# A change to a kernel

A Trainium2 kernel in raw Bass. Each change is traced through the code before it is run; then its result is given, and at the end why.

## The inputs

From the reference program:

~~~python
D_MODEL = 1024
BATCH = 1
SEQ = 256
DEPTH = 2
DEC_BATCH = 8
DEC_SEQ = 4
PAST_LEN = 1024
PAGE_SIZE = 128
N_EVEN = (DEPTH + 1) // 2
N_ODD = DEPTH // 2
H_A = 8
D_A = 64
Q_BLOCK = 128
MIX_A = H_A * D_A
H_B = 4
DK_B = 128
DV_B = 128
CONV_W = 4
DELTA_CHUNK = 64
CONV_DIM = H_B * (2 * DK_B + DV_B)
MIX_B = H_B * DV_B
MIX_EVEN = MIX_A + MIX_B
EVEN_WIDTHS = (MIX_A, MIX_A, MIX_A, H_A, CONV_DIM, H_B, H_B, MIX_B)
EVEN_PROJ = MIX_A * 3 + H_A + CONV_DIM + 2 * H_B + MIX_B
D_C = 2 * D_MODEL
H_C = 8
GD_C = D_C // H_C
CHUNK_C = 128
N_GROUPS = 4
EXPERTS_PER_GROUP = 8
N_EXPERTS = N_GROUPS * EXPERTS_PER_GROUP
TOP_K_INNER = 2
D_EXPERT = 256
EPS = 1e-6
kernel_name = 'fox_deltanet_gmlp_hmoe_step'
~~~

The reference program's inputs, by name, type and shape:

~~~text
x_prompt: float32 [1, 256, 1024]
x_sample: float32 [8, 4, 1024]
cache_k: float32 [1, 80, 128, 8, 64]
cache_v: float32 [1, 80, 128, 8, 64]
cache_logf: float32 [1, 80, 128, 8]
state_delta: float32 [1, 8, 4, 128, 128]
state_conv: float32 [1, 8, 3, 1536]
page_table: int32 [8, 8]
norm_mix: float32 [2, 1024]
norm_ffn: float32 [2, 1024]
norm_final: float32 [1024]
w_in_even: float32 [1, 1024, 3600]
w_out_even: float32 [1, 1024, 1024]
fox_forget_bias: float32 [1, 8]
dn_conv_w: float32 [1, 4, 1536]
dn_a_log: float32 [1, 4]
dn_dt_bias: float32 [1, 4]
dn_norm_w: float32 [1, 128]
w_in_odd: float32 [1, 1024, 4096]
gm_ln_w: float32 [1, 2048]
gm_ln_b: float32 [1, 2048]
gm_spatial_w: float32 [1, 8, 128, 128]
gm_spatial_b: float32 [1, 8, 128]
w_out_odd: float32 [1, 2048, 1024]
moe_router_group: float32 [2, 1024, 4]
moe_router_expert: float32 [2, 1024, 32]
moe_w_gate: float32 [2, 32, 1024, 256]
moe_w_up: float32 [2, 32, 1024, 256]
moe_w_down: float32 [2, 32, 256, 1024]
~~~

## The kernel

This version passes the check below. Parts that the changes do not touch are left out, as marked.

~~~python
from contextlib import ExitStack
import concourse.bass as bass
from concourse import mybir
F32 = mybir.dt.float32
I32 = mybir.dt.int32
ALU = mybir.AluOpType
ACT = mybir.ActivationFunctionType
AX = mybir.AxisListType
P = 128
D = 1024
KD = D // P
TP, NB, QS = 256, 8, 4
# ... lines 13 to 18 left out
NPAGE, PG = 8, 128
# ... lines 20 to 25 left out
NG, EG = 4, 8
NE = NG * EG
DE = 256
FT = DE // P
EC = 32
CS = 2 * EC
QE = P // EC
# ... lines 33 to 36 left out
NQ = NE // QE
# ... lines 38 to 40 left out
MSLOTS, RSLOTS = 3 * QE, 18
UNIT = 2048
EVEN_UNITS, ODD_UNITS, MOE_UNITS = 18, 24, MSLOTS * NQ
X_TURN = 2
X_EXPERT = QE * X_TURN + QE - 1
SWAPPABLE = QE * X_TURN
DC = 2048
NU = DC // P
HC = 8
SEMS = """x_loaded small_loaded rest_loaded pagetab_loaded ss_done rms_done h_ready hT_ps hT_dve hT_act
 first_ps fz_copied   fz_ln
 proj_ps proj_done w_used kv_ps kv_copied    cs27 cst_done cw_done
  conv_raw conv_done
 pa_s_ps pa_max pa_exp pa_p pa_pt_ps pa_pt pa_o_ps pa_o
 kpage_free vpage_free kt_ps kt_act kt_dve ks_done bias_pages sa_s_ps sa_max sa_exp sa_pt_ps sa_pt sa_o_ps sa_o
 s0_loaded dl_sq dl_ss_ps dl_rms dl_qk dl_tok_ps dl_tok dl_R_ps dl_eR dl_cols_ps dl_cols dl_dt dl_dtx dl_kk_ps dl_kk
 dl_mt dl_u_ps dl_u dl_t_ps dl_t dl_scaled dl_w_ps dl_w dl_qdec   dl_s_ps dl_s
 dl_o_ps dl_o dl_osq dl_oss_ps dl_orms dl_mixed dl_vexp dl_su_ps dl_su dl_st_out
  x_new ws_loaded ws_ps ws_done   gm_v_ps gm_v gm_u_ps gm_u gm_sum gm_sq
 gm_m_ps gm_m gm_t_ps gm_t gm_o_ps rl_ps rl_sb rt_e4x rt_exp2 rt_oh rank_ps flag_ready meta_rdy
 p_rdy p_chain pw_rdy spb_ps spb_act spb_dve g_ps xgd xga gu_ps silu act t_ps at_ev dn_ps y_ev o_ps xadd
 hot_ps hot_act hot_dve wd_half dn_half_ps
 rr_done  out_misc dve_chain act_chain pool_chain """.split()
class Named(dict):
    __getattr__ = dict.__getitem__
def build(nc, t):
    ctx = ExitStack()
    with ctx:
        def sb(name, shape, dt=F32):
            return ctx.enter_context(nc.sbuf_tensor(name, shape, dt))
        s = Named({n: ctx.enter_context(nc.semaphore(n)) for n in SEMS})
        s_w = [ctx.enter_context(nc.semaphore(f"w_slot{i}")) for i in range(RSLOTS)]
# ... lines 73 to 79 left out
        ring = arena[:, 0:RSLOTS * UNIT].rearrange("p (s n) -> p s n", s=RSLOTS)
        work = arena[:, SLOTS * UNIT:]
        vquad = ring[:, 0:SLOTS, :].rearrange("p (q b) (j c) -> p q b j c", b=4, j=4)
# ... lines 83 to 92 left out
        esr = sb("esr", [P, NE])
        osel = sb("osel", [P, EC + 1])
        fold = sb("fold", [P, 16])
        rev = sb("rev", [P, NE])
# ... lines 97 to 99 left out
        wr = sb("wr", [P, 2, KD, NG + NE])
        ptab = sb("ptab", [1, NB * NPAGE], I32)
        flag = sb("flag", [1, 2], I32)
        perm = sb("perm", [1, NE], I32)
# ... lines 104 to 211 left out
        av = wk(M + 3072, 2, DE)
# ... lines 213 to 220 left out
        nfw = ring[:, 12, 0:D]
# ... lines 222 to 227 left out
        hot_y, hot_sg = cst[:, 0:QC], cst[:, QC:QC + DE // QE]
# ... lines 229 to 244 left out
        oh12, moved = (rt[:, :, o:o + 2 * NE].rearrange("p t (a e) -> p t a e", a=2) for o in (148, 84))
# ... lines 246 to 253 left out
        WG, WU, WD = t["moe_w_gate"], t["moe_w_up"], t["moe_w_down"]
# ... lines 255 to 258 left out
        def kview(u):
            return ring[:, u % SLOTS, :].rearrange("p (k c) -> p k c", k=KD)
        def cview(u):
            return ring[:, u % SLOTS, :].rearrange("p (c d) -> p c d", c=2)
        def oslot(j):
            return j % SLOTS
        def oview(j):
            return ring[:, oslot(j), :].rearrange("p (c d) -> p c d", c=2)
        RL = MOE_UNITS // MSLOTS
        SEQ = [("unit", u) for u in range(MOE_UNITS)]
        in_slot = [[w for p, w in enumerate(SEQ) if p % RSLOTS == sl] for sl in range(RSLOTS)]
        def place(what):
            sl = SEQ.index(what) % RSLOTS
            return sl, in_slot[sl].index(what)
        def moe_slot(r, u):
            return place(("unit", u))[0] if isinstance(r, int) else u % MSLOTS
        def slot_loads(sl, layer):
            own = len(in_slot[sl]) + ((ROUNDS - 1) * RL if sl < MSLOTS else 0)
            if sl >= SLOTS:
                return layer * own
            return len(range(sl, EVEN_UNITS, SLOTS)) + layer * (own + ODD_UNITS // SLOTS)
        def wait_even(eng, u):
            eng.wait_ge(s_w[u % SLOTS], 16 * (u // SLOTS + 1))
        def wait_odd(eng, j):
            eng.wait_ge(s_w[oslot(j)], 16 * (slot_loads(oslot(j), 1) - ODD_UNITS // SLOTS + j // SLOTS + 1))
        def wait_first(eng, layer, what):
            sl, i = place(what)
            eng.wait_ge(s_w[sl], 16 * (slot_loads(sl, layer) + i + 1))
        def wait_moe(eng, layer, r, u):
            if isinstance(r, int):
                wait_first(eng, layer, ("unit", u))
            else:
                sl = u % MSLOTS
                eng.wait_ge(s_w[sl], 16 * (slot_loads(sl, layer) + len(in_slot[sl]) - RL + u // MSLOTS + 1) + r * (16 * RL))
        def more(eng, layer):
            eng.wait_ge(s.flag_ready, layer + 1)
            return eng.value_load(flag[0:1, layer:layer + 1], min_val=0, max_val=1)
# ... lines 296 to 347 left out
        def out_bank(q, j, first):
            return (5, 6, 7, 0, 1)[j] if first and q == NQ - 2 else row_bank(j)
        block = ctx.enter_context(nc.Block())
        @block.sync
        def _(sp):
            for i, (r0, n) in enumerate(TOK):
                src = t["x_prompt"][0, r0:r0 + n, :] if i < 2 else t["x_sample"].rearrange("b q d -> (b q) d")
                sp.dma_start(x[0:n, i, :], src).then_inc(s.x_loaded, 16)
# ... lines 356 to 364 left out
            for dst, src in small:
                sp.dma_start(dst, src).then_inc(s.small_loaded, 16)
            def load(sl, src):
                sp.dma_start(ring[:, sl, :].rearrange("p (a b) -> p a b", a=src.shape[1]) if len(src.shape) == 3
                             else ring[:, sl, :], src).then_inc(s_w[sl], 16)
            def even_used(u):
                if u < 14:
                    sp.wait_ge(s.proj_ps, 2 * (u + 1))
                elif u < 17:
# ... lines 374 to 376 left out
            def odd_used(j):
                if j < 8:
                    sp.wait_ge(s.gm_v_ps, v_no("s0" if j < 4 else "s1"))
                elif j < 16:
                    sp.wait_ge(s.gm_u_ps, u_no("s0" if j < 12 else "s1" if j < 14 else (3, 1)))
                elif j < 23:
# ... lines 383 to 385 left out
            def place_of(u):
                q, j = u // MSLOTS, u % MSLOTS
                return QE * q + (j // 2 if j < 2 * QE else j - 2 * QE)
            def moe_load(layer, r, u, which=None):
                j = u % MSLOTS
                e = place_of(u)
                m = (WG, WU, WD)[j % 2 if j < 2 * QE else 2]
                w = m[layer, e:e + 1] if which is None else m[layer, bass.ds(which, 1)]
                load(moe_slot(r, u), w.rearrange("e (p k) f -> p (e k f)", p=P))
            def down_half(layer, u, which, hf):
                sl, cs = moe_slot(0, u), slice(512 * hf, 512 * (hf + 1))
# ... lines 397 to 402 stand in the diff
                if j < 2 * QE:
                    sp.wait_ge(s.gu_ps, past(layer, 0, NQ, q + 1))
                else:
                    sp.wait_ge(s.dn_ps, past(layer, 0, NQ, q + 1))
                if place_of(old) == X_EXPERT:
                    sp.wait_ge(s.hot_ps, 4 * layer + (2 if j < 2 * QE else 3))
            def round_free(layer, r, u):
                q, j = u // MSLOTS, u % MSLOTS
# ... lines 411 to 414 left out
            def first_loads(layer):
                for u in range(RSLOTS, MOE_UNITS):
                    if u == MSLOTS * X_TURN:
                        sp.wait_ge(s.flag_ready, layer + 1)
                    which = None
# ... lines 420 to 428 stand in the diff
            def odd_load(j):
                load(oslot(j), odd_src[j])
            def odd_first(r):
                sp.wait_ge(s.gu_ps, past(0, r, NQ, NQ))
                for j in (0, 1, 6, 7):
# ... lines 434 to 446 left out
            for l in range(2):
                rest.append((wr[:, l, :, 0:NG], t["moe_router_group"][l].rearrange("(p k) g -> p k g", k=KD)))
                rest.append((wr[:, l, :, NG:NG + NE], t["moe_router_expert"][l].rearrange("(p k) g -> p k g", k=KD)))
            assert len(rest) == REST
            for dst, src in rest:
                sp.dma_start(dst, src).then_inc(s.rest_loaded, 16)
            for u in range(SLOTS, 14):
                even_used(u - SLOTS)
                load(u % SLOTS, even_src[u])
            sp.wait_ge(s.pagetab_loaded, 16)
            ck = t["cache_k"][0]
            pages = {}
            def page_no(t, bl):
                n = (4 * (t // NPAGE) + bl) * NPAGE + t % NPAGE
                return sp.value_load(ptab[0:1, n:n + 1], min_val=0, max_val=ck.shape[0] - 1)
            def k_batch(t):
                if t == 2:
                    sp.wait_ge(s.conv_raw, NCT)
                    sp.wait_ge(s.cs27, 2)
                elif t == 3:
                    sp.wait_ge(s.dl_ss_ps, 1)
                elif t > 3:
                    sp.wait_ge(s.kt_ps, 4 * (t - 4) + 4)
                for bl in range(4):
                    page = pages[t, bl] if (t, bl) in pages else page_no(t, bl)
                    sp.dma_start(kbuf[t % 4][bl:P:4].rearrange("p j c -> p (j c)"), ck[bass.ds(page, 1)]
# ... lines 473 to 479 left out
            sp.wait_ge(s.vpage_free, 64)
            for u in range(14, EVEN_UNITS):
                load(u % SLOTS, even_src[u])
            sp.wait_ge(s.sa_o, 6)
            sp.wait_ge(s.pa_o, HA)
            sp.dma_start(S0[:, :, :], t["state_delta"][0].rearrange("b h k v -> k (b h) v")).then_inc(s.s0_loaded, 16)
            for layer in range(2):
# ... lines 487 to 499 left out
                with sp.If(more(sp, layer) > 0):
                    with sp.Fori(1, ROUNDS) as r:
                        for u in range(MOE_UNITS):
# ... lines 503 to 508 left out
                with sp.Else():
                    for sl in range(MSLOTS):
                        wait_first(sp, layer, in_slot[sl][-1])
                        sp.sem_inc(s_w[sl], 16 * (ROUNDS - 1) * RL)
# ... lines 513 to 521 left out
            for j, i in enumerate(ROWS_FIRST):
                r0, m = TOK[i]
                sp.wait_ge(s.h_ready, rows_no(4) + j + 1)
# ... lines 525 to 529 left out
        def _(pool):
            nonlocal consts_made, ident_made
            n = [0]
            def ch(ins):
                n[0] += 1
                ins.then_inc(s.pool_chain, 1)
                pool.wait_ge(s.pool_chain, n[0])
            def sel(ap, pattern, base, cm, fill=0.0, op=ALU.is_ge):
                ch(nc.gpsimd.affine_select(out=ap, in_=ap, compare_op=op, fill=fill, base=base,
                                           pattern=pattern, channel_multiplier=cm))
            pool.dma_start(ptab[:, :], t["page_table"].rearrange("(o b) n -> o (b n)", o=1)).then_inc(s.pagetab_loaded, 16)
            ch(nc.gpsimd.memset(ident[:, :], 0.0))
            sel(ident[:, :], [[-1, P]], 0, 1, 1.0, ALU.not_equal)
            ident_made = n[0]
            ch(nc.gpsimd.memset(cum[:, :], 1.0))
            sel(ut, [[1, P]], 0, -1)
            ch(nc.gpsimd.memset(osel[:, :], 0.0))
            ch(nc.gpsimd.memset(osel[:, 1:2], 1.0))
            ch(nc.gpsimd.memset(negS[:, :], 0.0))
# ... lines 549 to 576 left out
            ch(nc.gpsimd.iota(turn_of[:, :], pattern=[[-QE * ECODE, NQ]], base=0, channel_multiplier=0,
                              allow_small_or_imprecise_dtypes=True))
            ch(nc.gpsimd.iota(esr[:, :], pattern=[[ECODE, NE]], base=-1, channel_multiplier=0,
                              allow_small_or_imprecise_dtypes=True))
            nc.gpsimd.iota(rev[:, :], pattern=[[-1, NE]], base=NE, channel_multiplier=0,
                           allow_small_or_imprecise_dtypes=True).then_inc(s.pool_chain, 1)
            n[0] += 1
            consts_made = n[0]
            pool.wait_ge(s.pagetab_loaded, 16)
            cl = t["cache_logf"][0]
            for grp in range(2):
                with pool.Fori(0, 4) as bl:
                    for pg in range(NPAGE):
                        page = pool.value_load(ptab[0:1, bass.ds(bl * NPAGE + (grp * 32 + pg), 1)], min_val=0,
                                               max_val=cl.shape[0] - 1)
                        pool.dma_start(lfp[:, grp, pg, bass.ds(bl * 8, 8)],
                                       cl[bass.ds(page, 1)].rearrange("a r h -> r (a h)")).then_inc(s.bias_pages, 16)
            pool.wait_ge(s.rest_loaded, 16 * REST)
            for l in range(2):
                nc.gpsimd.tensor_tensor(wr[:, l], wr[:, l],
                                        bc(nw[:, 2 * l + 1, :].rearrange("p (k o) -> p k o", o=1), [P, KD, NG + NE]),
                                        ALU.mult).then_inc(s.pool_chain, 1)
            cvp = t["cache_v"][0]
            pool.wait_ge(s.proj_ps, 28)
            pages = {}
            def page_no(grp, qd, bl, gi):
                n = (4 * grp + bl) * NPAGE + 4 * qd + gi
                return pool.value_load(ptab[0:1, n:n + 1], min_val=0, max_val=cvp.shape[0] - 1)
            def v_load(grp, qd):
                for bl in range(4):
                    for gi in range(4):
                        page = pages[qd, bl, gi] if grp else page_no(grp, qd, bl, gi)
                        pool.dma_start(vquad[gi:P:4, qd, bl].rearrange("p j c -> p (j c)"),
                                       cvp[bass.ds(page, 1)].rearrange("a (p j) h d -> (a p) (j h d)", j=4))\
# ... lines 611 to 617 left out
            pool.wait_ge(s.vpage_free, 16)
            v_load(1, 0)
            pool.wait_ge(s.vpage_free, 32)
# ... lines 621 to 625 left out
        def _(pe):
            mm = nc.tensor.matmul
            tr = nc.tensor.transpose
            def hT_copied(n, k):
                pe.wait_ge((s.hT_dve, s.hT_act)[k % 2], 4 * n + k // 2 + 1)
            def transpose_k(n, k, tiles=ROWS_FIRST):
# ... lines 632 to 635 left out
                if 1 in tiles:
                    last.then_inc(s.hT_ps, 1)
            def transpose_tile(src, j, late=()):
                for k in range(KD):
# ... lines 640 to 644 left out
                    if j == 2:
                        last.then_inc(s.hT_ps, 1)
# ... lines 647 to 679 left out
            for j in range(3):
                pe.wait_ge(s.h_ready, j + 1)
                transpose_tile(htok, j)
            def small():
                pe.wait_ge(s.pool_chain, consts_made)
                pe.wait_ge(s.small_loaded, 16 * SMALL)
# ... lines 686 to 754 left out
            def past_sums(grp):
                if grp == 0:
                    pe.wait_ge(s.ks_done, 1)
                for half in range(2):
                    for before in range(2):
                        for g in range(4):
# ... lines 761 to 765 left out
                            elif pg:
# ... lines 767 to 815 left out
            def k_transpose(n):
# ... lines 817 to 819 left out
                if kt_before(n) >= 0:
                    pe.wait_ge((s.kt_act, s.kt_dve)[kt_before(n) % 2], kt_before(n) // 2 + 1)
                for c in range(NPAIR):
                    last = tr(ps[:, kt_bank(n), P * c:P * (c + 1)], kbuf[t % 4][:, n % 4, P * c:P * (c + 1)], ident[:, :])
                last.then_inc(s.kt_ps, 1)
            def page_cols(pg):
                return ps[:, pg // 4, :].rearrange("p (j g a) -> p g j a", g=4, j=4)[:, pg % 4]
            def k_scores(t):
                grp, pg = t // NPAGE, t % NPAGE
                pe.wait_ge(s.kt_act, 2 * t + 2)
                pe.wait_ge(s.kt_dve, 2 * t + 2)
# ... lines 831 to 835 left out
                last.then_inc(s.kpage_free, 1)
            def past_bias(grp):
                pe.wait_ge(s.ks_done, grp + 2)
                if grp:
                    pe.wait_ge(s.sa_exp, 3)
# ... lines 841 to 848 left out
            def delta_rows(j):
# ... lines 850 to 852 left out
                elif j >= 2:
# ... lines 854 to 879 left out
            def k_scores_own(grp):
# ... lines 881 to 884 left out
                last.then_inc(s.sa_s_ps, 1)
            def weights_turned(grp, js):
                for j in js:
                    if j % 4 == 0:
                        pe.wait_ge(s.sa_exp, 3 * grp + j // 4 + 1)
# ... lines 890 to 893 left out
                if 8 in js:
                    last.then_inc(s.sa_pt_ps, 1)
            def values(grp):
                for qd in range(2):
                    pe.wait_ge(s_v[qd], 256 * (grp + 1))
                    for j in range(4):
                        for bl in range(4):
                            mm(ps[32 * bl:32 * bl + 32, 7, :], sPT[:, 4 * qd + j, 32 * bl:32 * bl + 32],
                               vquad[:, qd, bl, j], start=qd == 0 and j == 0, stop=False, skip_group_check=True)\
                                .then_inc(s.vpage_free, 1)
# ... lines 904 to 906 left out
                last.then_inc(s.sa_o_ps, 1)
            def outputs_turned(grp):
                pe.wait_ge(s.sa_o, 3 * grp + 1)
                for c in range(NPAIR):
                    last = tr(ps[:, 5, P * c:P * (c + 1)], sO[:, P * c:P * (c + 1)], ident[:, :])
                last.then_inc(s.sa_o_ps, 1)
            pe.wait_ge(s.dl_qk, 8)
            for grp in range(2):
                for n in range(36 * grp, 32 * grp + 32):
                    if n == 4:
                        past_bias(0)
                    if n == 38:
                        pe.wait_ge(s.sa_o, 3)
# ... lines 920 to 924 left out
                if grp == 0:
                    k_transpose(32)
                    k_transpose(33)
                    pe.wait_ge(s.kt_act, 16)
                    pe.wait_ge(s.kt_dve, 16)
# ... lines 930 to 932 left out
                    pe.wait_ge(s.sa_pt, 1)
# ... lines 934 to 936 left out
                else:
                    delta_rows(0)
                    delta_rows(1)
                    pe.wait_ge(s.kt_act, 32)
                    pe.wait_ge(s.kt_dve, 32)
# ... lines 942 to 944 left out
                    pe.wait_ge(s.sa_pt, 2)
# ... lines 946 to 955 left out
            pe.wait_ge(s.sa_o, 6)
# ... lines 957 to 1017 left out
            def o_sample(h):
                o, hs = ps[:, 6 + h % 2, TP:T], slice(TS * h, TS * (h + 1))
# ... lines 1020 to 1032 left out
            def state_change(j):
# ... lines 1034 to 1036 left out
                hs = slice(TS * h, TS * (h + 1))
# ... lines 1038 to 1063 left out
            def moe(layer, n):
# ... lines 1065 to 1080 left out
                rk = ps[:, 4, 0:3 * NE].rearrange("p (t e) -> p t e", t=3)
                mm(rk, one[0:1, :], bc(esr[0:1, :].rearrange("p (o e) -> p o e", o=1), [1, 3, NE]), start=True, stop=False,
# ... lines 1083 to 1087 left out
                mm(rk[:, 1:3, :], one, bc(ohs[:, 0:1, :], [P, 2, NE]), start=False, stop=False, skip_group_check=True)
                mm(rk[:, 2, :], one, ohs[:, 1, :], start=False, stop=True, skip_group_check=True).then_inc(s.rank_ps, 1)
                for j in range(3):
                    n_ = TOK[j][1]
                    last = mm(ps[:, 1, 0:NE], one[0:n_, :], ohs[0:n_, j, :], start=j == 0, stop=j == 2)
                last.then_inc(s.rank_ps, 1)
                spin(0, 4)
                def round_(r, part, ask=None):
                    def W(sm_, per, n):
                        pe.wait_ge(sm_, past(layer, r, per, n))
                    first = isinstance(r, int)
                    def gather(q, ks):
                        for k in ks:
                            if k == 0:
# ... lines 1102 to 1104 left out
                                if first and q == 0:
                                    pe.wait_ge(s.h_ready, rows_no(n) + 3)
                            if k >= 3:
                                W((s.xgd, s.xga)[(k - 3) % 2], 4 * NQ, 4 * q + (k - 3) // 2 + 1)
                            w = P + EC if first and q == X_TURN else P
                            for i in range(3):
                                last = mm(ps[:, row_bank(k), 0:w], htok[:, i, P * k:P * (k + 1)], pl[:, i, 0:w],
# ... lines 1112 to 1124 stand in the diff
                                          ring[:, sl:sl + 2, DE * k:DE * (k + 1)],
                                          start=k == 0, stop=k == KD - 1)
                        if KD - 1 in ks:
                            last.then_inc(s.gu_ps, 1)
                    def spread():
# ... lines 1130 to 1142 left out
                    def down(q):
                        for j in range(QE):
                            wait_moe(pe, layer, r, MSLOTS * q + 2 * QE + j)
# ... lines 1146 to 1148 left out
                        for f in range(FT):
                            for hf in range(2):
                                for j in range(QE):
                                    w = ring[:, moe_slot(r, MSLOTS * q + 2 * QE + j), :].rearrange("p (c d) -> p c d", c=2)
                                    last = mm(ps[EC * j:EC * (j + 1), 3 + hf, :], avT[:, q % 2, f, EC * j:EC * (j + 1)],
                                              w[:, f, 512 * hf:512 * (hf + 1)], start=f == 0, stop=f == FT - 1)
                        last.then_inc(s.dn_ps, 1)
# ... lines 1156 to 1162 stand in the diff
                            W(s.at_ev, NQ, q + 1)
                            W(s.y_ev, 2 * NQ, 2 * q)
                        for f in range(FT):
                            for j in range(QE):
                                w = ring[:, moe_slot(r, MSLOTS * q + 2 * QE + j), :].rearrange("p (c d) -> p c d", c=2)
# ... lines 1168 to 1188 left out
                    def out_rows(q, js=range(5)):
# ... lines 1190 to 1198 left out
                        for j in js:
# ... lines 1200 to 1202 left out
                            if j >= 3 and out_bank(q, j, first) == row_bank(j):
                                W(s.xadd, 5 * NQ, 5 * q + j - 2)
                            mm(ps[:, out_bank(q, j, first), :], pwT[:, q % 2, P * i:P * (i + 1)], ysb[:, 512 * hf:512 * (hf + 1)],
# ... lines 1206 to 1215 left out
                    def hot_gate_up():
                        sl, n_ = place(("unit", MSLOTS * X_TURN + 2 * (X_EXPERT % QE)))[0], DE // QE
                        for k in range(KD):
                            for j in range(QE):
                                c = DE * k + n_ * j
                                last = mm(ps[EC * j:EC * (j + 1), (X_TURN + 1) % 2, 0:2 * n_], xgT[0][:, k, P:P + EC],
                                          ring[:, sl:sl + 2, c:c + n_], start=k == 0, stop=k == KD - 1)
                        last.then_inc(s.hot_ps, 1)
                    def hot_down():
                        pe.wait_ge(s.hot_dve, 3 * layer + 2)
                        rows_taken(X_TURN + 1)
                        w = ring[:, place(("unit", MSLOTS * X_TURN + 2 * QE + X_EXPERT % QE))[0], :].rearrange("p (c d) -> p c d", c=2)
# ... lines 1228 to 1232 left out
                    def hot_out():
# ... lines 1234 to 1236 left out
                        for i in range(2):
                            for j in range(QE):
                                js = slice(EC * j, EC * (j + 1))
                                mm(ps[:, HOT_BANK[j], QC * i:QC * (i + 1)], hot_pT[js, P * i:P * (i + 1)], hot_y[js, :],
                                   start=True, stop=True)
                        for j in range(QE):
                            js = slice(EC * j, EC * (j + 1))
                            last = mm(ps[js, 3, 0:QC], hot_pT[js, TP:T], hot_y[js, :], start=True, stop=True)
                        last.then_inc(s.hot_ps, 1)
                    def turn(q):
                        if q:
                            if q == NQ - 1 and not first:
                                out_rows(q - 1)
                            gate_up(q, range(KD))
                            if first and q == X_TURN:
                                hot_gate_up()
                                pe.wait_ge(s.hot_act, 3 * layer + 1)
                            if first and q == X_TURN + 1:
                                pe.wait_ge(s.hot_act, 3 * layer + 3)
                            if first and q == X_TURN + 3:
# ... lines 1257 to 1259 left out
                            elif first:
                                out_rows(q - 1, (0, 1))
                            act_turn(q)
                            if first and q == NQ - 1:
# ... lines 1264 to 1270 left out
                        if first and q == NQ - 1:
# ... lines 1272 to 1277 left out
                        if first and q == 0:
                            spread()
                        if first and q == X_TURN - 1:
                            hot_in()
                        if first and q == X_TURN:
                            hot_down()
                        if first and q == X_TURN + 2:
                            hot_out()
                    if part == "turns":
# ... lines 1287 to 1295 left out
                    else:
                        for q in range(SPLIT, NQ):
                            turn(q)
                        if not first:
# ... lines 1300 to 1319 left out
            def project(base, ev, bank):
                if ev in ("s0", "s1"):
# ... lines 1322 to 1325 left out
                    for k in range(KD):
                        for qr in range(4):
                            last = mm(ps[TS * qr:TS * (qr + 1), 4, 0:QC], hT[:, k, TP:T],
                                      ring[:, oslot(a + qr), QC * k:QC * (k + 1)], start=k == 0, stop=k == KD - 1)
                else:
                    n, i = ev
                    for k in range(KD):
                        if base == 0 and ev == V_ORDER[0]:
                            hT_copied(2, k)
                        last = mm(ps[:, bank, :], hT[:, k, P * i:P * (i + 1)],
                                  ring[:, oslot(2 * n):oslot(2 * n) + 2, QC * k:QC * (k + 1)], start=k == 0, stop=k == KD - 1)
                return last
            for ev in V_ORDER:
# ... lines 1339 to 1341 left out
                elif ev != "s0":
# ... lines 1343 to 1375 left out
            for ev in U_ORDER:
# ... lines 1377 to 1379 left out
                elif ev == "s1":
# ... lines 1381 to 1435 left out
        def _(act):
# ... lines 1437 to 1442 left out
            act.dma_start(nw[:, 0, :], t["norm_mix"][0].rearrange("(p k) -> p k", k=KD)).then_inc(s.x_loaded, 16)
            act.dma_start(wsm[:, :, 0:8], w_in[:, :, 1536:1544]).then_inc(s.small_loaded, 16)
            act.dma_start(wsm[:, :, 8:16], w_in[:, :, 3080:3088]).then_inc(s.small_loaded, 16)
            def hT_odd(n_, k):
                act.wait_ge(s.hT_ps, KD * n_ + k + 1)
                if n_ % 2:
                    A_(hT[:, k, :], ps[:, x_bank(k), 0:T], ACT.Copy).then_inc(s.hT_act, 1)
                else:
                    A_(hT[:, k, :], ps[:, k, 0:T], ACT.Copy, scale=nw[:, n_, k:k + 1]).then_inc(s.hT_act, 1)
            def scale_rows(n_, i):
                m = TOK[i][1]
                act.wait_ge(s.rr_done, rms_no(n_) + 1)
                A_(htok[0:m, i, :].rearrange("t (k p) -> t p k", k=KD), x[0:m, i, :].rearrange("t (p k) -> t p k", k=KD),
                   ACT.Copy, scale=rr[0:m, 3 * n_ + i:3 * n_ + i + 1]).then_inc(s.h_ready, 1)
            def square(n_, i):
                m = TOK[i][1]
                A_(htok[0:m, i, :], x[0:m, i, :], ACT.Square,
                   accum_out=ss[0:m, 3 * n_ + i:3 * n_ + i + 1]).then_inc(s.ss_done, 1)
            def root(n_, j, i0, i1):
                act.wait_ge(s.ss_done, 3 * n_ + j)
                A_(rms[:, 3 * n_ + i0:3 * n_ + i1], ss[:, 3 * n_ + i0:3 * n_ + i1], ACT.Sqrt, scale=1.0 / D,
                   bias=epsb).then_inc(s.rms_done, 1)
# ... lines 1465 to 1476 left out
            act.wait_ge(s.x_loaded, 64)
# ... lines 1478 to 1539 left out
            for h in range(HA):
# ... lines 1541 to 1553 left out
                if h in (5, 6):
# ... lines 1555 to 1560 left out
                    last.then_inc(s.ks_done, 1)
# ... lines 1562 to 1564 left out
            def k_tile(m):
                act.wait_ge(s.kt_ps, m + 1)
                if m == 4:
                    act.wait_ge(s.out_misc, 16 * 11)
                if m >= 8 and m % 4 == 0:
                    act.wait_ge(s.kpage_free, m // 4 - 1)
                A_(kpT[m // 4 % 2][:, m % 4].rearrange("p c (b a) -> p c a b", b=4),
                   ps[:, kt_bank(m), :].rearrange("p (c a b) -> p c a b", c=NPAIR, b=4), ACT.Copy).then_inc(s.kt_act, 1)
            for grp in range(2):
                for m in range(36 * grp, 32 * grp + 32, 2):
                    k_tile(m)
                act.wait_ge(s.sa_max, grp + 1)
                for q in range(2):
                    A_(sS[:, 512 * q:512 * (q + 1)].rearrange("p (j a g) -> p j g a", j=4, g=4),
                       ps[:, q, :].rearrange("p (j g a) -> p j g a", j=4, g=4), ACT.Exp, bias=pmax[:, 16 + grp:17 + grp],
                       accum_out=psx[:, 3 * grp + q:3 * grp + q + 1]).then_inc(s.sa_exp, 1)
                A_(sS[:, 1024:1056], ps[:, 2, 0:TS], ACT.Exp, bias=pmax[:, 16 + grp:17 + grp],
                   accum_out=psx[:, 3 * grp + 2:3 * grp + 3]).then_inc(s.sa_exp, 1)
                if grp == 0:
                    k_tile(32)
                act.wait_ge(s.sa_pt_ps, grp + 1)
                ch(A_(sPT[:, 0:8, :], ps[:, 5:7, :].rearrange("p a (b c) -> p (a b) c", c=P), ACT.Copy))
                A_(sPT[0:TS, 8, :], ps[0:TS, 7, 0:P], ACT.Copy).then_inc(s.sa_pt, 1)
# ... lines 1588 to 1635 left out
            def moe(layer, n_):
# ... lines 1637 to 1646 left out
                def round_(r, part, ask=None):
                    first = isinstance(r, int)
                    def W(sm_, per, n):
                        act.wait_ge(sm_, past(layer, r, per, n))
                    def rows_in(q):
                        for k in range(1, KD, 2):
                            W(s.g_ps, KD * NQ, KD * q + k + 1)
                            w = P + EC if first and q == X_TURN else P
                            A_(xgT[q % 2][:, k, 0:w], ps[:, row_bank(k), 0:w], ACT.Copy, scale=nw[:, n_, k:k + 1])\
                                .then_inc(s.xga, 1)
                    def turn(q):
# ... lines 1658 to 1660 left out
                        A_(sg[:, q % 2], ps[:, q % 2, 0:DE], ACT.Silu).then_inc(s.silu, 1)
                        if first and q == X_TURN:
                            act.wait_ge(s.hot_ps, 4 * layer + 2)
                            A_(hot_sg, ps[:, (X_TURN + 1) % 2, 0:DE // QE], ACT.Silu).then_inc(s.hot_act, 1)
# ... lines 1665 to 1669 left out
                        if first and q == NQ - 1:
# ... lines 1671 to 1674 left out
                        if first and q == NQ - 1:
                            W(s.dn_ps, NQ, q + 1)
                            A_(ysb[:, 512:1024], ps[:, 4, :], ACT.Copy).then_inc(s.y_ev, 1)
                        if first and q == 0:
# ... lines 1679 to 1681 left out
                        if first and q == X_TURN - 1:
                            act.wait_ge(s.hot_ps, 4 * layer + 1)
                            A_(hot_pT, ps[:, 7, 0:T], ACT.Copy).then_inc(s.hot_act, 1)
                        if first and q == X_TURN:
                            act.wait_ge(s.hot_ps, 4 * layer + 3)
                            A_(hot_y, ps[:, 7, 0:QC], ACT.Copy).then_inc(s.hot_act, 1)
                    if part == "turns":
# ... lines 1689 to 1763 left out
        def _(dve):
# ... lines 1765 to 1770 left out
            def inverse(n_, j, i0, i1):
                dve.wait_ge(s.rms_done, rms_no(n_) + j)
                V.reciprocal(rr[:, 3 * n_ + i0:3 * n_ + i1], rms[:, 3 * n_ + i0:3 * n_ + i1]).then_inc(s.rr_done, 1)
            def hT_even(n_):
                for k in range(0, KD, 2):
                    dve.wait_ge(s.hT_ps, KD * n_ + k + 1)
                    if n_ % 2:
                        V.tensor_copy(hT[:, k, :], ps[:, x_bank(k), 0:T]).then_inc(s.hT_dve, 1)
                    else:
                        V.tensor_scalar(hT[:, k, :], ps[:, k, 0:T], nw[:, n_, k:k + 1], None,
                                        ALU.mult).then_inc(s.hT_dve, 1)
# ... lines 1782 to 1793 left out
            for j, i in enumerate(ROWS_FIRST):
# ... lines 1795 to 1797 left out
                V.tensor_scalar(htok[0:m, i, :], x[0:m, i, :], rr[0:m, i:i + 1], None, ALU.mult).then_inc(s.h_ready, 1)
# ... lines 1799 to 1839 left out
            for c in range(NCT):
# ... lines 1841 to 1843 left out
                for w in range(CW):
# ... lines 1845 to 1848 left out
                    elif w < CW - 1:
# ... lines 1850 to 1861 left out
            ch(last)
            for h in range(HA):
                for i in range(2):
                    last = V.tensor_scalar(maskA[:, h, P * i:P * (i + 1)], negS, nlf[:, i, h:h + 1], None, ALU.add)
            last.then_inc(s.cw_done, 1)
            dve.wait_ge(s.dl_rms, 1)
            V.reciprocal(rec[:, :], rec[:, :]).then_inc(s.dl_rms, 1)
            dve.wait_ge(s.cs27, 2)
            dve.wait_ge(s.bias_pages, 16 * 64)
            ch(V.tensor_scalar(lfp[:, :, :, :], lfp[:, :, :, :], -1.0, None, ALU.mult))
            for pg in range(NPAGE):
                dst, src = acc[:, :, 32 * pg:32 * pg + 32], lfp[:, :, pg, :]
                if pg == 0:
                    last = V.tensor_copy(dst, src)
                else:
                    last = V.tensor_tensor(dst, src, acc[:, :, 32 * pg - 32:32 * pg], ALU.add)
                ch(last)
            V.tensor_copy(rep_q[0:TS, :].rearrange("p (b q) -> p b q", q=QS),
                          bc(ident[0:TS, 0:TS].rearrange("p (b q) -> p b q", q=1), [TS, TS, QS])).then_inc(s.ks_done, 1)
# ... lines 1881 to 1918 left out
            def k_tile(m):
                dve.wait_ge(s.kt_ps, m + 1)
                if m == 5:
                    dve.wait_ge(s.out_misc, 16 * 11)
                if m >= 8 and m % 4 == 1:
                    dve.wait_ge(s.kpage_free, m // 4 - 1)
                V.tensor_copy(kpT[m // 4 % 2][:, m % 4].rearrange("p c (b a) -> p c a b", b=4),
                              ps[:, kt_bank(m), :].rearrange("p (c a b) -> p c a b", c=NPAIR, b=4)).then_inc(s.kt_dve, 1)
# ... lines 1927 to 1956 left out
            for grp in range(2):
                for m in range(36 * grp + 1, 32 * grp + 32, 2):
                    k_tile(m)
                dve.wait_ge(s.sa_s_ps, grp + 1)
                V.tensor_reduce(pmax[:, 16 + grp:17 + grp], ps[:, 0:3, :].rearrange("p a b -> p (a b)")[:, 0:1056],
                                AX.X, ALU.max, negate=True).then_inc(s.sa_max, 1)
# ... lines 1963 to 1967 left out
                dve.wait_ge(s.sa_exp, 3 * grp + 3)
# ... lines 1969 to 1975 left out
                dve.wait_ge(s.sa_o_ps, 2 * grp + 1)
                V.tensor_scalar(sO, ps[:, 7, :], pinv[:, 16 + grp:17 + grp], None, ALU.mult).then_inc(s.sa_o, 1)
# ... lines 1978 to 1980 left out
                dve.wait_ge(s.sa_o_ps, 2 * grp + 2)
                for e in range(2):
# ... lines 1983 to 1987 left out
                    last.then_inc(s.sa_o, 1)
# ... lines 1989 to 2085 left out
            def first_of(dst, eq, width, base):
                rv = bc(rev[:, NE - width:NE].rearrange("p (o c) -> p o c", o=1), [P, 3, width])
# ... lines 2088 to 2090 left out
            def moe(layer, n_):
# ... lines 2092 to 2105 left out
                rv = bc(rev[:, NE - NG:NE].rearrange("p (o c) -> p o c", o=1), [P, 3, NG])
# ... lines 2107 to 2115 left out
                ch(V.tensor_tensor(eqa, lem, bc(v1, [P, 3, NE]), ALU.is_equal))
                first_of(oh1, eqa, NE, 0)
                ch(V.scalar_tensor_tensor(lem, oh1, -2.0 * BIG, lem, ALU.mult, ALU.add))
                ch(V.tensor_reduce(v2, lem, AX.X, ALU.max))
                ch(V.tensor_tensor(eqa, lem, bc(v2, [P, 3, NE]), ALU.is_equal))
                first_of(oh2, eqa, NE, 0)
# ... lines 2122 to 2126 left out
                rank = ps[:, 4, 0:3 * NE].rearrange("p (t e) -> p t e", t=3)
# ... lines 2128 to 2137 left out
                def counts():
                    dve.wait_ge(s.rank_ps, 2 * layer + 2)
                    V.tensor_scalar(over, ps[:, 1, 0:NE], float(EC), None, ALU.is_gt)
                    ch(V.tensor_reduce(fmx, ps[:, 1, 0:NE], AX.X, ALU.max))
                def swap():
# ... lines 2143 to 2147 left out
                    V.tensor_scalar(hx, hrev, -float(ECODE), float(ECODE * (NE - X_EXPERT)), ALU.mult, ALU.add)
# ... lines 2149 to 2161 left out
                    V.tensor_copy(perm[:, :], swap_x[0:1, :]).then_inc(s.flag_ready, 1)
# ... lines 2163 to 2171 left out
                def round_(r, part, ask=None):
# ... lines 2173 to 2201 left out
                    def rows_out(q):
# ... lines 2203 to 2207 left out
                        for j in range(1, 5):
# ... lines 2209 to 2211 left out
                            V.tensor_tensor(xs, xs, ps[:, out_bank(q, j, first), :], ALU.add).then_inc(s.xadd, 1)
# ... lines 2213 to 2252 left out
                    first = isinstance(r, int)
# ... lines 2254 to 2315 left out
                def opening():
# ... lines 2317 to 2319 left out
                    else:
                        dve.wait_ge(s.ws_loaded, 80)
                        for j, i in enumerate(ROWS_FIRST):
# ... lines 2323 to 2325 left out
                            V.scalar_tensor_tensor(htok[0:m, i, :], x[0:m, i, :], rr[0:m, 12 + i:13 + i], nfw[0:m, :],
                                                   ALU.mult, ALU.mult).then_inc(s.h_ready, 1)
# ... lines 2328 to 2342 left out
            dve.wait_ge(s.rest_loaded, 16 * REST)
# ... lines 2344 to 2411 left out
~~~

## The check

Each version is built for the chip and then run in the instruction-level simulator with its race detector on. The run must end, and the outputs must be finite and agree with the reference within bounds. A version can fail by a data race, a semaphore race, a deadlock, NaN or inf, wrong values, a read of memory that it has not written, or a refusal by the build. The simulator fills memory that was never written with NaN and refuses most reads of bytes that still belong to an earlier tile. The race detector takes semaphore waits and drains, with what follows from them, as order. Queue order serves between TensorE's matmuls and transposes, except in the row-tile case below; on another engine it does not order a compute instruction's write after an earlier compute instruction's read, whatever the distance. It also counts as data races, when nothing orders them, two engines on one PSUM bank and 32-partition quadrant, reads included; two matmuls from different row tiles of one tiling mode into one bank and quadrant; and two Pool instructions in which different Q7 cores both read or both write the same 16 partitions, the cores being counted from each operand's start partition. A wait on an engine's compute instruction covers its earlier compute instructions. Most reads of SBUF or PSUM bytes last written under another tensor's name are refused, padding included.

## Change 1, to the kernel above

~~~diff
--- before.py
+++ after.py
@@ -397,6 +397,12 @@
                 sp.dma_start(ring[:, sl, :].rearrange("p (c d) -> p c d", c=FT)[:, :, cs],
                              WD[layer, bass.ds(which, 1)].rearrange("e (p c) d -> p (e c) d", p=P)[:, :, cs])\
                     .then_inc(s.wd_half if hf else s_w[sl], 16)
+            def rows_part(layer, u, which, part):
+                j, sl = u % MSLOTS, moe_slot(0, u)
+                m = (WG, WU)[j % 2]
+                ks = slice(KD // 2 * DE * part, KD // 2 * DE * (part + 1))
+                sp.dma_start(ring[:, sl, ks], m[layer, bass.ds(which, 1)].rearrange("e (p k) f -> p (e k f)", p=P)[:, ks])\
+                    .then_inc(s_w[sl] if part else s.wd_half, 16)
             def first_free(layer, u):
                 old = u - RSLOTS
                 q, j = old // MSLOTS, old % MSLOTS
@@ -420,9 +426,16 @@
                     if u >= MSLOTS * X_TURN:
                         which = sp.value_load(perm[0:1, place_of(u):place_of(u) + 1], min_val=0, max_val=NE - 1)
                     first_free(layer, u)
-                    if u < MOE_UNITS - QE:
+                    if u < MOE_UNITS - MSLOTS:
                         moe_load(layer, 0, u, which)
+                    elif u < MOE_UNITS - QE:
+                        rows_part(layer, u, which, 0)
                     else:
+                        if u == MOE_UNITS - QE:
+                            for v in range(MOE_UNITS - MSLOTS, MOE_UNITS - QE):
+                                rows_part(layer, v, sp.value_load(perm[0:1, place_of(v):place_of(v) + 1], min_val=0,
+                                                                  max_val=NE - 1), 1)
+                            which = sp.value_load(perm[0:1, place_of(u):place_of(u) + 1], min_val=0, max_val=NE - 1)
                         down_half(layer, u, which, 0)
                 for u in range(MOE_UNITS - QE, MOE_UNITS):
                     down_half(layer, u, sp.value_load(perm[0:1, place_of(u):place_of(u) + 1], min_val=0, max_val=NE - 1), 1)
@@ -1112,13 +1125,18 @@
                                           start=i == 0, stop=i == 2)
                             last.then_inc(s.g_ps, 1)
                     def gate_up(q, ks):
-                        if 0 in ks:
+                        if first and q == NQ - 1 and 0 in ks:
+                            pe.wait_ge(s.wd_half, 16 * (3 * QE * layer + 2 * QE))
+                        elif 0 in ks:
                             for j in range(2 * QE):
                                 wait_moe(pe, layer, r, MSLOTS * q + j)
                             if q >= 2:
                                 W(s.act, NQ, q - 1)
                         for k in ks:
                             W((s.xgd, s.xga)[k % 2], 4 * NQ, 4 * q + k // 2 + 1)
+                            if first and q == NQ - 1 and k == KD // 2:
+                                for j in range(2 * QE):
+                                    wait_moe(pe, layer, r, MSLOTS * q + j)
                             for j in range(QE):
                                 sl = moe_slot(r, MSLOTS * q + 2 * j)
                                 last = mm(ps[EC * j:EC * (j + 1), q % 2, :], xgT[q % 2][:, k, EC * j:EC * (j + 1)],
@@ -1156,7 +1174,7 @@
                     def down_half(hf):
                         q = NQ - 1
                         if hf:
-                            pe.wait_ge(s.wd_half, 16 * QE * (layer + 1))
+                            pe.wait_ge(s.wd_half, 16 * 3 * QE * (layer + 1))
                         else:
                             for j in range(QE):
                                 wait_moe(pe, layer, r, MSLOTS * q + 2 * QE + j)
~~~

### Trace

1. Inventory, in diff order.
 - Hunk 1 adds `rows_part`: it loads half of a gate or up unit into `ring[:, sl, ks]`. Part 0 increments `wd_half`, part 1 increments `s_w[sl]`.
 - Hunk 2, in `first_loads`: units from `MOE_UNITS - MSLOTS` up to `MOE_UNITS - QE` load part 0 at their place. All part 1 loads are issued at `u == MOE_UNITS - QE`, ahead of the `down_half(…, 0)` loads.
 - Hunk 3, in `gate_up`: for the first round's last turn, the opening `wait_moe` calls and the `act` wait give way to `wd_half >= 16 * (3 * QE * layer + 2 * QE)`. The `wait_moe` calls move to `k == KD // 2`.
 - Hunk 4: the wait in `down_half(1)` becomes `16 * 3 * QE * (layer + 1)`.

2. Constants. EC = 32 and QE = 128 // 32 = 4. NQ = 32 // 4 = 8, MSLOTS = 12, RSLOTS = 18 and MOE_UNITS = 96. KD = 8 and DE = 256. The last turn is q = 7, with units 84 to 95: 84 to 91 are gate and up, 92 to 95 are down.

3. Shapes. `KD // 2 * DE` = 1024, so part 0 is columns 0:1024 and part 1 is 1024:2048 of a 2048-wide slot. The source, `[1, 1024, 256]` as `"e (p k) f -> p (e k f)"`, is [128, 2048], sliced the same way. `gate_up` reads `DE * k:DE * (k + 1)`, so k = 0..3 reads only part 0 and k = 4..7 only part 1. Tensor choice `(WG, WU)[j % 2]` agrees with `moe_load` for j < 8. The extents match.

4. Do the slots free up in time? `first_free(84)` has old = 66, q = 5, j = 6, so it waits for turn 5's `gu_ps`. Units 86 to 89 (old 68 to 71, j = 8 to 11) wait for turn 5's `dn_ps`. Units 90 and 91 (old 72, 73) and 92 to 95 (old 74 to 77) wait for turn 6's `gu_ps`. Part 1 of unit v is issued after `first_free(v)` on the same sequencer, so its half of the slot is free as well. None of these waits needs turn 7, so PE and SP do not wait on each other in a ring here.

5. Counts on `s_w`. Units 84 to 91 each still add 16 to `s_w[sl]`, now from part 1, and units 92 to 95 add 16 from `down_half(…, 0)`. `wait_first` expects one load per unit, so the totals hold. At k = 4 the `wait_moe` calls show part 1 landed. For k = 0..3, part 0 rests on `wd_half` alone.

6. Counts on `wd_half`. Per layer, part 0 gives 8 DMAs (128) and `down_half(…, 1)` gives 4 (64), 192 in all. That is `16 * 3 * QE`. The final wait in `down_half(1)` is 192 for layer 0 and 384 for layer 1, so it asks for every increment so far. The new wait is 128 for layer 0 and 192 + 128 = 320 for layer 1. These totals agree with the constants, so no hang comes from a miscount.

7. Does 128 mean that the eight part 0 loads landed? SP issues, in order:
 - part 0 of 84 to 91, on `wd_half`;
 - part 1 of 84 to 91, on `s_w`;
 - `down_half(…, 0)` for 92 to 95, on `s_w`;
 - `down_half(layer, u, …, 1)` for 92 to 95, on `wd_half` again.

 After `first_free(95)` only value loads of `perm` and DMA starts follow. The `down_half` body printed is `sl, cs = …` and then the `dma_start`, with no wait. The trailing loop is `for u in range(MOE_UNITS - QE, MOE_UNITS): down_half(…, 1)`, also with no wait.

8. Is there any order from PE's `wd_half` wait back to those last four DMAs? The last SP wait before them is turn 6's `gu_ps`, which PE signals at the end of `gate_up(6)`. PE reaches the turn 7 wait later, but SP does not wait for PE to pass it. So up to twelve DMAs can be adding to `wd_half` while PE waits for 128.

9. Could queue order rescue it? All the DMAs come from SP. The Trainium skill's DMA page says that completion is not FIFO per issuing engine, and that with several DMAs in flight on one semaphore a wait for a partial count can pass on a later DMA's early engine completions. A case: seven part 0 loads give 112, the eighth has given 8, and a second half of a down weight has given 8. The count is 128, and PE starts k = 0 on a slot that is not fully landed. The 128 threshold can therefore be met by different sets of increments.

10. Contrast with the old use of this semaphore: the old wait, `16 * QE * (layer + 1)`, equalled every increment issued, so no other mix could meet it. The same holds for `rest_loaded` (`16 * REST`). The new intermediate threshold breaks that property. For layer 1, PE first took 192 in layer 0's `down_half(1)`, which makes the base exact, yet 320 is as ambiguous as 128.

11. What does the bad wait expose? The matmuls for k = 0..3 read `ring[:, sl:sl + 2, …]`. No other PE wait covers part 0 before k = 4. An unordered read of SBUF against the DMA's write is thus a consequence of the same fault. The first thing wrong is the wait itself, which increments with no order between them can satisfy.

12. The removed `W(s.act, NQ, q - 1)`: for q = 7 it held PE off bank 7 % 2 = 1 until the activation product of turn 5 was done. `turn` prints `gate_up(q, …)` and then `act_turn(q)`, so `act_turn(6)` precedes `gate_up(7)` on PE. Its own waits are in lines left out, as are some of those of `down`. Whether they cover the product of turn 5 cannot be settled from the printed lines, and the verdict does not rest on it.

13. Other readers of the changed state. Later rounds pass `first` false and keep the old branch, including `wait_moe` and the `act` wait. The extra `value_load` calls re-read `perm` for places 28 to 31 with the same bounds. `flag_ready` was waited for at `u == MSLOTS * X_TURN` = 24, before any of them.

14. Weighing. Shapes, slot frees and totals agree. The one certain fault is the intermediate wait on `wd_half`, shared by part 0 loads and the unordered second halves of the down weights. It exists structurally on every schedule, whatever the actual arrival times. The unordered read in step 11 follows from it, and finite values may still come out right in a lucky run. The forecast is a semaphore race reported at the turn 7 wait of `gate_up` in layer 0.

Verdict before the run: it fails with a semaphore race (chance of passing: 8 in 100).

### Result

The version failed with a semaphore race.

~~~text
SemaphoreRace: SP (I-2284) increments semaphore 225:wd_half from 128 to 144 and is not ordered after PE (I-9984)'s wait for it >= 128, which can be met by SP (I-1966) (incremented it to 16), SP (I-1981) (incremented it to 32), SP (I-1996) (incremented it to 48), SP (I-2011) (incremented it to 64), SP (I-2026) (incremented it to 80), SP (I-2041) (incremented it to 96), SP (I-2056) (incremented it to 112), SP (I-2071) (incremented it to 128) and also by SP (I-1981) (incremented it to 32), SP (I-1996) (incremented it to 48), SP (I-2011) (incremented it to 64), SP (I-2026) (incremented it to 80), SP (I-2041) (incremented it to 96), SP (I-2056) (incremented it to 112), SP (I-2071) (incremented it to 128) and this update: on hardware the wait may pass after either.
~~~

## Trying a fix

Steps 7 to 10 found it: PE's I-9984 is the layer 0 `wd_half` wait in `gate_up`, I-1966 to I-2071 are the eight part 0 loads, and I-2284 (128 to 144) is the first `down_half(…, 1)`. It needs order after those eight, which an SP wait supplies.

~~~diff
--- before.py
+++ after.py
@@ -438,4 +438,5 @@
                             which = sp.value_load(perm[0:1, place_of(u):place_of(u) + 1], min_val=0, max_val=NE - 1)
                         down_half(layer, u, which, 0)
+                sp.wait_ge(s.wd_half, 16 * (3 * QE * layer + 2 * QE))
                 for u in range(MOE_UNITS - QE, MOE_UNITS):
                     down_half(layer, u, sp.value_load(perm[0:1, place_of(u):place_of(u) + 1], min_val=0, max_val=NE - 1), 1)
~~~

SP now holds the four second halves until the count is 128 in layer 0 and 320 in layer 1, so only part 0 loads can meet either threshold. The wait depends on DMAs already issued, so it adds no ring of waits, and the totals stay at 192 per layer. The remaining risk is the dropped `act` wait on bank 1; the `xgd` wait for turn 7 or `act_turn(6)` likely covers that product. Chance of passing: 87 in 100.

The patched version passed the check.

The pass confirms that the SP wait orders the second halves after the eight part 0 loads; the patched version was not run on a chip. It cures the fault and gives up the overlap of those four loads with part 0. The forecast's "only part 0 loads can meet either threshold" is false for 320: layer 0's 192, second halves included, count too. Its cover for the dropped `act` wait rests partly on left-out lines.

## Why change 1 failed

An increment is safe when it is ordered after the wait, or after the increments that the wait counted; this is the race detector's rule for a wait for at least a count. Before the change, turn 7 waited for each slot's own `s_w` count through `wait_moe`, which no second half raised. A chip could be harmed (not run): turn 7 could multiply by weights that have not landed.

The trace in hindsight. Steps 7 and 8 decided it, and they hold: SP issues the second halves after the part 0 loads with nothing that waits for them or for PE to pass its turn 7 wait. Step 6's totals stand in the patched version. The mix in step 9 (112 + 8 + 8) is a chip case; the message's mix is seven whole increments plus a later one. Step 12 rested on left-out lines about the dropped `W(s.act, NQ, q - 1)`. The patched version still drops it and passed, so the simulator found no fault there; the printed lines do not show what covers it. Step 11's read of part 0 still rests on `wd_half` in the patched version, and no race was reported on it.

To carry over. When loads are split and some are put on a semaphore that later DMAs also raise, check for each wait that every increment it does not count is ordered after the wait, or after the increments that it counts; otherwise its count can be met by the wrong loads.
